# A change to a kernel

A Trainium2 kernel in Tile. Each change is traced through the code before it is run; then its result is given, and at the end why.

## The inputs

From the reference program:

~~~python
D_MODEL = 1024
BATCH = 1
SEQ = 256
DEPTH = 2
GRID_W = 64
CTX_LEN = 256
HEAD_DIM = 64
N_MIXERS = 4
GROUP_W = D_MODEL // N_MIXERS
MIX_W = N_MIXERS * GROUP_W
A_HEADS = GROUP_W // HEAD_DIM
A_KV_HEADS = A_HEADS // 2
WINDOW = 128
WIN_BLOCK = 128
B_HEADS = GROUP_W // HEAD_DIM
NB_ROWS = 8
NB_COLS = 16
NB_KEY_COLS = 2 * NB_COLS
CONV_W = 3
D_HEADS = GROUP_W // HEAD_DIM
SCAN_CHUNK = 64
LB_FLOOR = 1e-20
ROPE_THETA = 10000.0
AXIS_DIM = HEAD_DIM // 2
PEER_HEADS = 8
PEER_NKEYS = 128
PEER_EXPERTS = PEER_NKEYS * PEER_NKEYS
PEER_DQ = D_MODEL // 4
PEER_TOPK = 16
PEER_TOKEN_BLOCK = 128
N_MOD = 6
EPS = 1e-6
MASK_VALUE = -1e30
SPLIT_SIZES = (A_HEADS * HEAD_DIM, A_KV_HEADS * HEAD_DIM, A_KV_HEADS * HEAD_DIM,
               B_HEADS * HEAD_DIM, B_HEADS * HEAD_DIM, B_HEADS * HEAD_DIM,
               GROUP_W, GROUP_W, GROUP_W,
               GROUP_W, GROUP_W, GROUP_W, GROUP_W, GROUP_W)
IN_W = sum(SPLIT_SIZES)
_drawn_inputs = setup_inputs
def setup_inputs(seed: int = 0) -> dict:
    key = jax.random.key(seed)
    ks = jax.random.split(key, 21)
    nrm = lambda k, shape, s: jax.random.normal(k, shape, jnp.float32) * s
    return {
        'x': nrm(ks[0], (BATCH, SEQ, D_MODEL), 1.0),
        'c': nrm(ks[1], (BATCH, D_MODEL), 1.0),
        'ctx': nrm(ks[2], (BATCH, CTX_LEN, D_MODEL), 1.0),
        'c_ctx': nrm(ks[3], (D_MODEL,), 1.0),
        'w_mod': nrm(ks[4], (DEPTH, D_MODEL, N_MOD * D_MODEL), 0.5 * D_MODEL ** -0.5),
        'b_mod': nrm(ks[5], (DEPTH, N_MOD * D_MODEL), 0.02),
        'norm_mix': 1.0 + nrm(ks[6], (DEPTH, D_MODEL), 0.02),
        'norm_ffn': 1.0 + nrm(ks[7], (DEPTH, D_MODEL), 0.02),
        'w_in': nrm(ks[8], (DEPTH, D_MODEL, IN_W), D_MODEL ** -0.5),
        'conv_w': nrm(ks[9], (DEPTH, CONV_W, GROUP_W), CONV_W ** -0.5),
        'attn_sink': nrm(ks[10], (DEPTH, A_HEADS), 0.5),
        'na_rpb': nrm(ks[11], (DEPTH, B_HEADS, 2 * NB_ROWS - 1, 2 * NB_COLS - 1), 0.1),
        'lb_logits': nrm(ks[12], (DEPTH, GROUP_W), 0.5),
        'group_norm': 1.0 + nrm(ks[13], (DEPTH, MIX_W), 0.02),
        'w_out': nrm(ks[14], (DEPTH, MIX_W, D_MODEL), MIX_W ** -0.5),
        'peer_wq': nrm(ks[15], (DEPTH, D_MODEL, PEER_HEADS * PEER_DQ), D_MODEL ** -0.5),
        'peer_k1': nrm(ks[16], (DEPTH, PEER_NKEYS, PEER_DQ // 2), (PEER_DQ // 2) ** -0.5),
        'peer_k2': nrm(ks[17], (DEPTH, PEER_NKEYS, PEER_DQ // 2), (PEER_DQ // 2) ** -0.5),
        'peer_u': nrm(ks[18], (DEPTH, PEER_EXPERTS, D_MODEL), D_MODEL ** -0.5),
        'peer_v': nrm(ks[19], (DEPTH, PEER_EXPERTS, D_MODEL), PEER_HEADS ** -0.5),
        'final_norm': 1.0 + nrm(ks[20], (D_MODEL,), 0.02),
    }
def setup_inputs(seed=0):
    import zlib
    import numpy as np
    out = dict(_drawn_inputs(seed))
    spreads = {}
    factors = {'norm_mix': 4.002,
     'norm_ffn': 4.656,
     'attn_sink': 8.0,
     'na_rpb': 8.0,
     'group_norm': 4.936,
     'final_norm': 2.962}
    for name, (base, spread) in spreads.items():
        noise = np.random.default_rng([zlib.crc32(name.encode()), seed]).standard_normal(out[name].shape)
        drawn = base * np.exp(spread * noise) if base else spread * noise
        out[name] = jnp.asarray(drawn.astype(out[name].dtype))
    for name, factor in factors.items():
        out[name] = (out[name] * factor).astype(out[name].dtype)
    return out
~~~

## The kernel

This version passes the check below. Parts that the changes do not touch are left out, as marked.

~~~python
import math
from contextlib import ExitStack
import numpy as np
import concourse.bass as bass
import concourse.tile as tile
from concourse import mybir
F32 = mybir.dt.float32
F32R = mybir.dt.float32r
BF16 = mybir.dt.bfloat16
I32 = mybir.dt.int32
U32 = mybir.dt.uint32
U8 = mybir.dt.uint8
AF = mybir.ActivationFunctionType
ALU = mybir.AluOpType
AX = mybir.AxisListType
PSUM = bass.MemoryType.PSUM
DRAM = bass.MemoryType.DRAM
P = 128
D = 1024
KT = 8
C = 256
T = 512
DEPTH = 2
EPS = 1e-6
NEG = -1e30
LOG_FLOOR = math.log(1e-20)
NE = 128
NHEAD = 8
TOPK = 16
SIZES = (256, 128, 128, 256, 256, 256, 256, 256, 256, 256, 256, 256, 256, 256)
NAMES = ("aq", "ak", "av", "bq", "bk", "bv", "cx", "cb", "cc", "dq", "zf", "zb", "di", "dg")
SLABS = ("dq", "zf", "zb", "di", "aq", "akv", "bq", "bk", "bv", "cx", "cc", "cb", "dg")
WIDE = ("di", "bv", "dg")
LEVELS = (64, 32, 16, 8, 4, 2, 1)
REGIONS = ((0, 1, 16), (1, 2, 8), (2, 4, 5), (4, 8, 3), (8, 16, 1))
NCAND = sum((a1 - a0) * nb for a0, a1, nb in REGIONS)
SMALL = ([("cT", (KT, 2))]
         + [(f"{n}{l}", s) for l in range(DEPTH)
            for n, s in (("b_mod", (6, KT)), ("norm_mix", (KT,)), ("norm_ffn", (KT,)), ("group_norm", (KT,)),
                         ("conv_w", (2, 3)), ("sink", (4,)))]
         + [("fin", (KT,)), ("lb", (2, 2)), ("ident", (P,)), ("ones", (P,)), ("iota", (P,))])
FIRST = np.r_[0:D, D + 768:2 * D]
TABLES = "natural_log_exp_and_others"
ORDERS = (('d_z:0', 'd_z:1', 'd_q', 'd_in', 'consts', 'a_proj', 'd_level:0', 'd_level:5', 'd_level:4', 'd_level:2', 'd_level:1', 'd_level:3', 'd_level:6', 'd_states:0', 'd_level:7', 'a_attn:3', 'd_states:1', 'a_attn:0', 'b_q', 'd_out', 'a_attn:2', 'b_v', 'b_k', 'b_attn:3', 'a_attn:1', 'd_gate', 'b_attn:2', 'b_attn:0', 'd_norm', 'b_attn:1', 'c_x', 'c_c', 'a_norm', 'b_norm', 'c_b'), ('consts', 'd_z:0', 'd_in', 'd_z:1', 'd_q', 'a_proj', 'd_level:0', 'd_level:3', 'd_states:0', 'd_level:1', 'd_level:7', 'a_attn:2', 'd_level:4', 'a_attn:3', 'd_level:5', 'd_level:2', 'd_states:1', 'd_level:6', 'd_out', 'b_k', 'd_gate', 'b_v', 'b_q', 'b_attn:2', 'a_norm', 'b_attn:3', 'c_x', 'c_c', 'c_b', 'd_norm', 'b_norm'))
HIGH = ('ssvsssssssssvsssvsssvssssv', 'vvvvvvsvvvsssvvsvsvvsssssv')
LOW = ('vvvgvvgvgvgvvvgvvvgggvvggv', 'gvgvvvgvgvgvgggvvggvgvvggg')
FIRST_SLABS = (("zf", 0), ("zf", 1), ("zb", 0))
NSP0 = 36
HELD = (0, 2, 4, 6)
NROW = 5
LOOK = 4
SPQ = (1.0, 1.0)
SPG = (0.5, 4.0)
LKT = 2
LKV = 1
SPX = ((0, 2), (0, 0))
LOWQ = ('g', 'g')
LOWU = ('g', 'g')
LOWV = (("vv", "gg"), ("vv", "vv"))
GATED = (1, 4)
VALUES = (5, 0)
USTAGE = 0
MANUAL = {getattr(mybir.EngineType, e) for e in ("DVE", "Pool", "Activation", "PE")}
POOLS = "v"
PLAN = ((1, 0, 0, 0, 1, 0, 0, 4), (0, 0, 0, 0, 0, 1, 0, 1))
EARLY = (16,)
LATER = (0,)
EARLYB = 3
MANG = None
MODS0 = 60
NSP1 = 88
MODS1 = (5,)
TICK1 = (8, 4, 3)
ND = 3
SPLITG = ('f', 's')
def _columns():
    start = dict(zip(NAMES, np.cumsum((0,) + SIZES[:-1]).tolist()))
    cols = {n: np.arange(start[n], start[n] + s) for n, s in zip(NAMES, SIZES)}
    heads = cols["aq"].reshape(4, 64)
    cols["aq"] = heads[[0, 2, 1, 3]].reshape(-1)
    cols["akv"] = np.concatenate([cols["ak"], cols["av"]])
    return np.concatenate([cols[n] for n in SLABS])
def _constants():
    out = {}
    t = np.arange(C)
    inv = np.float32(10000.0) ** (-np.arange(0, 32, 2, dtype=np.float32) / np.float32(32))
# ... lines 87 to 102 left out
    i = np.arange(P)[None, :]
    lm = np.zeros((P, len(LEVELS) + 1, P), np.int32)
    for n, s in enumerate(LEVELS):
        lm[:, n] = (j // (2 * s) == i // (2 * s)) & ((j // s) != (i // s))
    lm[:, -1] = i == j
# ... lines 108 to 112 left out
def _rpb_index():
    qc = np.arange(64)
    win0 = np.clip(qc - 8, 0, 48)
    kc = np.arange(64)
    ok = (kc[None, :] >= win0[:, None]) & (kc[None, :] < win0[:, None] + 16)
    dcol = np.clip(kc[None, :] - qc[:, None], -15, 15) + 15
    r = np.arange(4)
    drow = r[None, :] - r[:, None] + 7
    return drow, dcol, ok
def _layout(inp):
    a = {}
    f = lambda v: np.ascontiguousarray(v)
    xT = np.concatenate([inp["ctx"][0], inp["x"][0]], 0).T
    a["xT"] = f(xT.reshape(KT, P, T).transpose(1, 0, 2))
    cT = np.stack([inp["c_ctx"], inp["c"][0]], -1)
    small = {"cT": cT.reshape(KT, P, 2).transpose(1, 0, 2)}
# ... lines 129 to 139 left out
    small["lb"] = inp["lb_logits"].reshape(DEPTH, 2, P).transpose(2, 1, 0)
    small["ident"] = np.eye(P, dtype=np.float32)
    small["ones"] = np.ones((P, P), np.float32)
    small["iota"] = np.tile(np.arange(P, dtype=np.float32), (P, 1))
    assert [(n, x.shape[1:]) for n, x in small.items()] == list(SMALL)
    a["small"] = f(np.concatenate([x.reshape(P, -1) for x in small.values()], 1))
    w = inp["w_in"][:, :, _columns()]
# ... lines 147 to 163 left out
class Kernel:
    def __init__(self, tc, A, out, dbg=None):
        self.tc, self.nc, self.A, self.out = tc, tc.nc, A, out
        self.dbg = dbg or (lambda *a: None)
        self.n = 0
        self.nsplit = 0
        self.nslab = 0
        self.nmm = 3
        self.shared = {}
    def nm(self, s):
        self.n += 1
        return f"{s}_{self.n}"
    def t(self, pool, shape, dt=F32, tag=None, bufs=None):
        pool, bufs = self.shared.get(tag, (pool, bufs))
        kw = {} if bufs is None else {"bufs": bufs}
        return pool.tile(shape, dt, tag=tag, name=self.nm(tag), **kw)
    def split(self, pool, w, tag, bufs, low="gpsimd", high="scalar"):
        nc = self.nc
        h = self.t(pool, list(w.shape), F32R, tag + "H", bufs)
        lo = self.t(pool, list(w.shape), F32R, tag + "L", bufs)
        if high == "scalar":
            nc.scalar.activation(h, w, AF.Copy)
        else:
            nc.vector.tensor_copy(h, w)
        e = nc.gpsimd if low == "gpsimd" else nc.vector
        e.tensor_tensor(lo, w, h.bitcast(F32), op=ALU.subtract)
        return h, lo
    def mm3(self, ps, lhs, rhs, start=True, stop=True, skip=False):
        nc = self.nc
        n = len(lhs)
        seq = [(lhs[k][m], rhs[k][0]) for k in range(n) for m in range(2)] + [(lhs[k][0], rhs[k][1]) for k in range(n)]
        for m, (x, y) in enumerate(seq):
            nc.tensor.matmul(ps, x, y, start=start and m == 0, stop=stop and m == len(seq) - 1, skip_group_check=skip)
# ... lines 197 to 207 left out
        self.ident, self.ones, self.iota = (self.small[n] for n in ("ident", "ones", "iota"))
# ... lines 209 to 215 left out
    def mixer_consts(self, pool):
        nc, A = self.nc, self.A
        m = self.t(pool, [P, len(LEVELS) + 1, P], I32, tag="big")
        nc.sync.dma_start(m, A["lmask"])
        self.lmask = self.t(pool, [P, len(LEVELS) + 1, P], U8, tag="lmask")
        nc.gpsimd.tensor_copy(self.lmask, m)
        self.cos = self.t(pool, [P, C], tag="cos")
        nc.sync.dma_start(self.cos, A["cos"])
        self.sin = self.t(pool, [P, C], tag="sin")
        nc.sync.dma_start(self.sin, A["sin"])
    def silu_c(self, pool):
        nc = self.nc
        c = self.small["cT"]
        a = self.t(pool, [P, KT, 2], tag="cv1")
        l1 = self.t(pool, [P, KT, 2], tag="cv2")
        self.sc = self.t(pool, [P, KT, 2], tag="silu_c")
        self.sigmoid(a, l1, c)
        nc.vector.tensor_tensor(self.sc, c, a, op=ALU.mult)
    def sigmoid(self, out, tmp, z, tmp2=None):
        nc = self.nc
        nc.scalar.activation(tmp, z, AF.Abs)
        nc.scalar.activation(tmp, tmp, AF.Exp, scale=-1.0)
        nc.scalar.activation(tmp, tmp, AF.Ln, bias=self.one)
        nc.vector.scalar_tensor_tensor(out, z, 0.0, tmp, op0=ALU.min, op1=ALU.subtract)
        nc.scalar.activation(out, out, AF.Exp)
    def silu_rows(self, pool, pspool, tag):
        nc = self.nc
        rows = self.t(pool, [P, 2, D], tag="silu_rows", bufs=1)
        for v in range(2):
            for h in range(2):
                ps = self.t(pspool, [P, 4, P], tag=tag)
                for k in range(4):
                    nc.tensor.matmul(ps[:, k, :], self.sc[:, h * 4 + k, v:v + 1].to_broadcast([P, P]), self.ident,
                                     start=True, stop=True)
                nc.scalar.activation(rows[:, v, h * 512:h * 512 + 512], ps.rearrange("p k n -> p (k n)"), AF.Copy)
        return rows
    def mod_rows(self, l, m, d, modt, rows, pool=None, tag="wraw", bufs=None, streams=(0, 1), junk=None):
        nc = self.nc
        w = self.t(pool, [P, KT, P], tag=tag, bufs=bufs).rearrange("p k n -> p (k n)")
        nc.sync.dma_start(w, self.A["w_modT"][l, m, d])
        for v in streams:
            j = self.t(junk, [P, T], tag="modj" if junk else "t2").bitcast(BF16)
            nc.vector.tensor_tensor_reduce(j, w, rows[:, v, :], 1.0, self.bmod[l][:, m, d:d + 1],
                                           op0=ALU.mult, op1=ALU.add, accum_out=modt[m][d // 4][:, d % 4, v:v + 1])
    def mod_first(self, c0, n, m, d0, modt, pool, pspool):
        nc = self.nc
        ws = []
# ... lines 263 to 268 left out
        ps = self.t(pspool, [2, 512], tag="mm")
# ... lines 270 to 276 left out
        nc.vector.tensor_tensor(modt[m][d0 // 4][:, d0 % 4:d0 % 4 + nd], pt[:, :nd], b, op=ALU.add)
    def fold_norm(self, modt, m, h, norm, v=0):
        x = modt[m][h][:, :, v:]
        self.nc.vector.scalar_tensor_tensor(x, x, 1.0, norm[:, h * 4:h * 4 + 4].unsqueeze(2).to_broadcast(list(x.shape)),
                                            op0=ALU.add, op1=ALU.mult)
    def rstd_from(self, out, ps, n, eng=None):
        nc = self.nc
        nc.scalar.activation(out, ps, AF.Ln, scale=1.0 / n, bias=self.eps)
        nc.scalar.activation(out, out, AF.Exp, scale=-0.5)
    def norm_start(self):
        self.sqsum = self.t(None, [P, T], tag="t2")
        self.rstd = self.t(None, [P, T], tag="rstd")
    def sumsq(self, k, c, psp, tag, eng=None):
        nc = self.nc
        if k == 0:
            nc.scalar.activation(self.sqsum[:, c], self.xT[:, k, c], AF.Square)
            return
        sq = self.t(None, [P, T], tag="t2")
        nc.scalar.activation(sq[:, c], self.xT[:, k, c], AF.Square)
        if k < KT - 1:
            (eng or nc.vector).tensor_tensor(self.sqsum[:, c], self.sqsum[:, c], sq[:, c], op=ALU.add)
        else:
            ps = self.t(psp, [P, T], tag=tag)
            nc.tensor.matmul(ps[:, c], self.ones, self.sqsum[:, c], start=True, stop=False)
            nc.tensor.matmul(ps[:, c], self.ones, sq[:, c], start=False, stop=True)
            self.rstd_from(self.rstd[:, c], ps[:, c], D)
    def norm_mod(self, lo, modt, msc, msh, wp):
        nc = self.nc
        H = self.t(None, [P, KT, T], F32R, tag="hH")
        L = self.t(None, [P, KT, T], F32R, tag="hL")
# ... lines 307 to 316 left out
        return H, L
    def halves(self, lo):
        return [(s, slice(max(lo, s * C), s * C + C)) for s in (1, 0) if lo < s * C + C]
    def resid(self, d, src, gate, s, c, off=0):
        x = src[:, c.start - off:c.stop - off]
        self.nc.vector.scalar_tensor_tensor(self.xT[:, d, c], x, gate[d // 4][:, d % 4, s:s + 1],
                                            self.xT[:, d, c], op0=ALU.mult, op1=ALU.add)
    def in_slab(self, l, name, ct):
        e = {"s": "scalar", "v": "vector", "g": "gpsimd"}
        n = self.nslab
        self.nslab += 1
        return self.w_slab(self.A["w_in"][l, SLABS.index(name) * 2 + ct], e[HIGH[l][n % len(HIGH[l])]],
                           (e[LOW[l][n % len(LOW[l])]],))
    def w_slab(self, src, high="vector", low=("gpsimd", "vector")):
        nc = self.nc
        w = self.t(None, [P, KT, P], tag="wraw")
        nc.sync.dma_start(w, src)
        self.nsplit += 1
        return self.split(None, w, "w", None, low=low[self.nsplit % len(low)], high=high)
    def proj(self, w, hx, lo, psp, cut=False):
        ps = self.t(psp, [P, T], tag="mm", bufs=self.nmm)
        for c in ([c for _, c in self.halves(lo)] if cut else [slice(lo, T)]):
            self.mm3(ps[:, c], [(w[0][:, k, :], w[1][:, k, :]) for k in range(KT)],
                     [(hx[0][:, k, c], hx[1][:, k, c]) for k in range(KT)])
        return ps
    def hgrn_lb(self, pool):
        nc = self.nc
        V = nc.vector
# ... lines 345 to 347 left out
        V.tensor_tensor(lg, lg, mx.unsqueeze(2).to_broadcast([P, 2, 2]), op=ALU.subtract)
# ... lines 349 to 354 left out
        V.tensor_tensor(lg, lg, ls.unsqueeze(2).to_broadcast([P, 2, 2]), op=ALU.subtract)
# ... lines 356 to 361 left out
        V.tensor_tensor(amc, a, c, op=ALU.subtract)
# ... lines 363 to 367 left out
    def gates(self, l, z, ct, k_out, G_out, rev, pool):
        nc = self.nc
        V, S = nc.vector, nc.scalar
# ... lines 371 to 373 left out
        S.activation(a, a, AF.Exp, scale=-1.0)
        S.activation(a, a, AF.Ln, bias=self.one)
        V.scalar_tensor_tensor(ls, z, 0.0, a, op0=ALU.min, op1=ALU.subtract)
        u = self.t(pool, [P, T], tag="t2")
        V.tensor_tensor(u, ls, z, op=ALU.subtract)
# ... lines 379 to 387 left out
        V.scalar_tensor_tensor(a, ls, amc, mx, op0=ALU.min, op1=ALU.subtract)
        S.activation(a, a, AF.Exp)
        S.activation(a, a, AF.Ln, bias=self.one)
        V.tensor_tensor(a, a, mx, op=ALU.add)
# ... lines 392 to 399 left out
        V, S, Gp = nc.vector, nc.scalar, nc.gpsimd
# ... lines 401 to 439 left out
    def hgrn_level(self, n, at, l, q, k, G, pool, psp):
        nc = self.nc
        V, S, Gp = nc.vector, nc.scalar, nc.gpsimd
# ... lines 443 to 445 left out
        KB = self.t(pool, [P, 2, T], tag="big")
        QB = self.t(pool, [P, 2, T], tag="big")
        if s == 0:
            Gp.tensor_tensor(KB[:, :, lo:], k[0][:, :, lo:], k[1][:, :, lo:], op=ALU.add)
            Q = q
        else:
# ... lines 452 to 469 left out
            Q = QB
        for t0 in range(lo // P, 4, 2):
# ... lines 472 to 478 left out
            for hh in range(2):
# ... lines 480 to 483 left out
                else:
                    V.copy_predicated(dst, self.lmask[:, n].unsqueeze(1).to_broadcast([P, 4, P]), src)
    def hgrn_out(self, at, di, dirs, psp):
        nc = self.nc
        def o(tt, hh):
# ... lines 489 to 501 left out
    def attention(self, name, l, qT, kx, kc, v, heads, tt, y, pool, psp, mask=None, sink=None):
        nc = self.nc
        V, S = nc.vector, nc.scalar
# ... lines 505 to 539 left out
        for h, (qi, ki, half, vc) in enumerate(heads):
# ... lines 541 to 543 left out
            PT = self.t(pool, [P, 4, P], tag="PT", bufs=2)
# ... lines 545 to 549 left out
    def group_norm(self, y, tts, pool):
        nc = self.nc
        lo = tts[0]
        ss = self.t(pool, [P, 4], tag="ss", bufs=2)
        for tt in tts:
            j = self.t(pool, [P, 256], tag="junk", bufs=1)
            nc.scalar.activation(j, y[:, tt, :], AF.Square, accum_out=ss[:, tt:tt + 1])
        rstd = self.t(pool, [P, 4], tag="rg", bufs=2)
        self.rstd_from(rstd[:, lo:], ss[:, lo:], 256)
        for tt in tts:
            nc.vector.tensor_scalar(y[:, tt, :], y[:, tt, :], rstd[:, tt:tt + 1], None, op0=ALU.mult)
    def y_split(self, l, k, src, lo, yT):
        gn = self.gn[l][:, k:k + 1]
        self.nc.scalar.activation(yT[0][:, k, lo:], src, AF.Copy, scale=gn)
        self.nc.vector.scalar_tensor_tensor(yT[1][:, k, lo:], src, gn, yT[0][:, k, lo:].bitcast(F32),
                                            op0=ALU.mult, op1=ALU.subtract)
    def group_out(self, l, g, y, tts, yT, psp):
        for ct in range(2):
            pt = self.t(psp, [P, T], tag="tr")
            for tt in tts:
                self.nc.tensor.transpose(pt[:, tt * P:(tt + 1) * P], y[:, tt, ct * P:(ct + 1) * P], self.ident)
            self.y_split(l, g * 2 + ct, pt[:, tts[0] * P:], tts[0] * P, yT)
    def mixers(self, l, modt, tick=None, pre=()):
        nc, A, tc = self.nc, self.A, self.tc
        V, S, Gp = nc.vector, nc.scalar, nc.gpsimd
        last = l == DEPTH - 1
        lo = C if last else 0
        tts = list(range(lo // P, 4))
        with ExitStack() as es:
            fp = es.enter_context(tc.tile_pool(name=f"fp{l}", bufs=1))
            psp = es.enter_context(tc.tile_pool(name=f"ps{l}", bufs=2, space=PSUM))
            hx = self.norm_mod(0, modt, 1, 0, fp)
            slabs = list(pre)
            def feat(name, ct, lo):
                w = slabs.pop(0) if slabs else self.in_slab(l, name, ct)
                b.nfeat += 1
                ps = self.proj(w, hx, lo, psp, last and b.nfeat <= 3)
                if tick:
                    ticks(1)
                return ps
            def rows(name, dst, scale=1.0, lo=0):
                for ct in range(2):
                    ps = feat(name, ct, lo)
                    S.activation(dst[:, ct, lo:], ps[:, lo:], AF.Copy, scale=scale)
# ... lines 594 to 607 left out
            def ticks(n):
                b.nslab += n
                tick(b.nslab)
            def tokens(ps, lo, out):
                x = self.t(fp, [P, T], tag="t2")
                S.activation(x[:, lo:], ps[:, lo:], AF.Copy)
                pt = self.t(psp, [P, 4, P], tag="tr")
                for tt in range(lo // P, 4):
                    nc.tensor.transpose(pt[:, tt, :], x[:, tt * P:(tt + 1) * P], self.ident)
                if out is not None:
                    V.tensor_copy(out, pt)
                return pt
# ... lines 620 to 622 left out
            def d_q():
                b.q = self.t(fp, [P, 2, T], tag="dq")
                rows("dq", b.q, lo=lo)
            def d_z(d):
                if d == 0:
                    self.cmask = self.t(fp, [P, T], tag="cmask")
                    nc.sync.dma_start(self.cmask, A["cmask"])
                kk = self.t(fp, [P, 2, T], tag=f"dk{d}")
                gg = self.t(fp, [P, 2, T], tag=f"dG{d}")
                for ct in range(2):
                    self.gates(l, feat(("zf", "zb")[d], ct, 0), ct, kk[:, ct, :], gg[:, ct, :], d == 1, fp)
                b.kd[d], b.Gd[d] = kk, gg
            def consts():
                self.mixer_consts(fp)
            def d_states(d):
                b.states[d] = self.hgrn_states(l, d, b.q, b.kd[d], b.Gd[d], b.di, fp, psp, fp)
            def d_in():
                b.di = self.t(fp, [P, 4, 256], tag="di")
                for n, ps in enumerate(wide("di", 0)):
                    S.activation(b.di[:, n * 2:n * 2 + 2], ps, AF.Copy)
            def d_level(n):
                if n == 0:
                    b.at = self.t(fp, [P, 2, 4, 2, P], tag="attnT")
                self.hgrn_level(n, b.at, l, b.q, b.kd, b.Gd, fp, psp)
            def d_out():
                of = self.hgrn_out(b.at, b.di, [b.states[0], b.states[1]], psp)
                b.yd = self.t(fp, [P, 4, 256], tag="yd")
                for tt in tts:
                    yv = b.yd[:, tt, :].rearrange("p (c h d) -> p h c d", c=2, h=2)
                    for hh in range(2):
                        V.tensor_copy(yv[:, hh], of(tt, hh))
            def d_gate():
                for n, ps in enumerate(wide("dg", lo)):
                    sg, tmp = [self.t(fp, [P, T], tag="t2").rearrange("p (t c) -> p t c", c=256) for _ in range(2)]
                    self.sigmoid(sg, tmp, ps)
                    V.tensor_tensor(sg, sg, ps, op=ALU.mult)
                    y = b.yd[:, lo // P + n * 2:lo // P + n * 2 + 2]
                    V.tensor_tensor(y, y, sg, op=ALU.mult)
            def d_norm():
                self.group_norm(b.yd, tts, fp)
# ... lines 663 to 676 left out
            def a_attn(tt):
                if not hasattr(b, "ya"):
                    b.ya = self.t(fp, [P, 4, 256], tag="ya")
                if tt >= 2:
                    amask = self.t(fp, [P, 2, T], tag="big")[:, 0, :]
                    nc.sync.dma_start(amask, A["amask"][:, tt - 2, :])
                heads = [(0, 0, 0, 0), (1, 0, 0, 0), (0, 0, 1, 64), (1, 0, 1, 64)]
                self.attention("a", l, b.aq, lambda ki: b.ak[:, ki, :], lambda ki: b.ak[:, ki, :C], b.av, heads, tt, b.ya,
                               fp, psp, mask=lambda h: amask, sink=self.sink[l])
            def a_norm():
                self.group_norm(b.ya, tts, fp)
            def b_q():
                b.bq = self.t(fp, [P, 2, T], tag="dk0")
                rows("bq", b.bq, 0.125, lo)
            def b_k():
                b.bk = self.t(fp, [P, 2, T], tag="dk1")
                rows("bk", b.bk)
            def b_v():
                b.bv = self.t(fp, [P, 4, 256], tag="dG0")
                for n, ps in enumerate(wide("bv", 0)):
                    S.activation(b.bv[:, n * 2:n * 2 + 2], ps, AF.Copy)
# ... lines 698 to 710 left out
            def b_norm():
                self.group_norm(b.yb, tts, fp)
            def c_x():
                b.u = self.t(fp, [P, 2, T], tag="big")
                rows("cx", b.u, lo=lo)
# ... lines 716 to 767 left out
    def top16(self, v, i, s, s2):
        V = self.nc.vector
        V.max(v[:, 0:8], s)
        V.max_index(i[:, 0:8], v[:, 0:8], s)
        V.match_replace(s2, v[:, 0:8], s, -3.0e38)
        V.max(v[:, 8:16], s2)
        V.max_index(i[:, 8:16], v[:, 8:16], s2)
    def chosen(self, tts, v, i, ts, eid, pool):
        nc = self.nc
        V, Gp = nc.vector, nc.gpsimd
# ... lines 778 to 808 left out
    def gates_of(self, ts, pool, after):
        V = self.nc.vector
        shape = list(ts.shape)
        te = self.t(pool, shape, tag="te", bufs=1)
        V.tensor_tensor(te, ts, ts[:, :, :, 0:1].to_broadcast(shape), op=ALU.subtract)
        with self.tc.issue_after(after):
            self.nc.scalar.activation(ts, te, AF.Exp)
        sm = self.t(pool, shape[:3], tag="gsum", bufs=1)
        V.tensor_reduce(sm, ts, axis=AX.X, op=ALU.add)
        V.reciprocal(sm, sm)
        V.tensor_tensor(ts, ts, sm.unsqueeze(3).to_broadcast(shape), op=ALU.mult)
    def slots(self, xs, pool, psp):
        pt = self.t(psp, [P, 4, P], tag="G")
        for n, x in enumerate(xs):
            self.nc.tensor.transpose(pt[:, n, :], x.rearrange("p h k -> p (h k)"), self.ident)
        sl = self.t(pool, [P, 3, P], tag="slots", bufs=3)
        self.nc.scalar.activation(sl, pt[:, :3], AF.Copy)
        return sl
    def split_gates(self, sl, pool):
        gh = self.t(pool, [P, P], F32R, tag="gH", bufs=1)
        self.nc.scalar.activation(gh, sl[:, 2], AF.Copy)
        g = self.t(pool, [P, 2, P], tag="gHL", bufs=2)
        self.nc.scalar.activation(g[:, 0], gh.bitcast(F32), AF.Copy)
        self.nc.vector.tensor_tensor(g[:, 1], sl[:, 2], g[:, 0], op=ALU.subtract)
        return g
    def gathered(self, l, gate, h2, idx, gates, gp, mods, modt):
        nc = self.nc
        V, S, Gp = nc.vector, nc.scalar, nc.gpsimd
        N = NHEAD * TOPK
# ... lines 838 to 843 left out
        def fetch():
            if todo:
                n, k = todo.pop()
                x = self.t(gp, [P, D], tag="row", bufs=NROW)
                if n == "m":
                    nc.sync.dma_start(x, self.A["w_modT"][k])
                else:
                    Gp.indirect_dma_start(out=x, out_offset=None, in_=rows[n],
                                          in_offset=bass.IndirectOffsetOnAxis(ap=idx[:, k:k + 1], axis=0))
                ring.append((n, k, x))
# ... lines 854 to 862 left out
        for _ in range(LOOK):
            fetch()
        yield
        acc = accp = None
# ... lines 867 to 912 left out
    def peer(self, l, mods, todo=()):
        nc, A, tc = self.nc, self.A, self.tc
        V, S, Gp = nc.vector, nc.scalar, nc.gpsimd
        last = l == DEPTH - 1
        modt = mods[l]
        lo = C if last else 0
        dl = C if last else P
# ... lines 920 to 923 left out
        with ExitStack() as es:
            cp = es.enter_context(tc.tile_pool(name=f"pc{l}", bufs=1))
            dp = es.enter_context(tc.tile_pool(name=f"pd{l}", bufs=1, space=DRAM))
            psp = es.enter_context(tc.tile_pool(name=f"pp{l}", bufs=2, space=PSUM))
# ... lines 928 to 930 left out
            def low(s):
                return tuple({"g": "gpsimd", "v": "vector"}[x] for x in s)
            def u_load(i, spilling=False):
                return [self.w_slab(A["uT"][l, i + e], "scalar", low(LOWU[l] if spilling else "g")) for e in range(2)]
            def u_pair(ws):
                ga = self.t(cp, [P, 2, n], tag="ga", bufs=3)
                for e, (wh, wl) in enumerate(ws):
                    ps = self.t(psp, [P, n], tag="S")
                    self.mm3(ps, [(wh[:, k, :], wl[:, k, :]) for k in range(KT)],
                             [(h2[0][:, k, dl:], h2[1][:, k, dl:]) for k in range(KT)])
                    self.gelu = S.activation(ga[:, e, :], ps, AF.Gelu_apprx_tanh)
                return ga
            def spill(upto):
                while self.spilled < min(upto, nsp):
                    i = self.spilled
                    self.spilled += 2
                    nc.sync.dma_start(sp_d[i:i + 2].rearrange("i j t -> j i t"), u_pair(u_load(i, True)))
            self.spilled = 0
            self.later = []
            with ExitStack() as e1:
                sp = e1.enter_context(tc.tile_pool(name=f"psm{l}", bufs=1))
                pgp = e1.enter_context(tc.tile_pool(name=f"pgp{l}", bufs=2, space=PSUM))
# ... lines 953 to 955 left out
                with tc.tile_pool(name=f"pq{l}", bufs=2) as qp:
# ... lines 957 to 984 left out
                    self.gates_of(ts[:, c], sp, self.gelu.ins)
                    if not last:
                        idx = self.t(cp, [P, NHEAD * TOPK], I32, tag="idx")
                        V.tensor_copy(idx, eid[:, 0].rearrange("p h k -> p (h k)"))
# ... lines 989 to 991 left out
                    jf = self.t(sp, [P, 4, NHEAD, TOPK], tag="jf")
                    c = slice(dts[0], 4)
                    V.tensor_copy(ei[:, c], eid[:, c])
                    V.tensor_scalar(ei[:, c], ei[:, c], 127, None, op0=ALU.bitwise_and)
                    V.tensor_copy(jf[:, c], ei[:, c])
                    Gp.tensor_tensor(eid[:, c], eid[:, c], jf[:, c], op=ALU.subtract)
                if not last:
                    work = self.gathered(l, modt[5], h2, idx, gates, cp, todo, mods)
                    self.gps, self.early = (pgp, "G"), True
                base += 2 * SPX[l][1]
                spill(base)
                with tc.tile_pool(name=f"pg{l}", bufs=1) as gp, (tc.manual_schedule(engines={getattr(mybir.EngineType, e) for e in MANG}) if MANG else ExitStack()):
                    sls = [self.slots((jf[:, tt], eid[:, tt], ts[:, tt]), gp, pgp) for tt in dts]
                    gs = [self.split_gates(sl, gp) for sl in sls] if "s" in SPLITG[l] else None
                    for n_tt, (tt, sl) in enumerate(zip(dts, sls)):
                        for b in range(4):
                            st = self.t(gp, [P, NE, 32], tag="gst", bufs=2)
                            for t0 in range(0, 32, 4):
                                x = b * 32 + t0
                                fast = SPLITG[l][x // 4 % len(SPLITG[l])] == "s"
                                xdt = F32R if fast else F32
                                X = self.t(gp, [P, 4, P], xdt, tag="X" if fast else "Xf", bufs=3)
                                if fast:
                                    pg = self.t(pgp, [P, 4, 2, P], tag="G2")
                                    Y = self.t(gp, [P, 4, 2, P], F32R, tag="Y", bufs=3)
# ... lines 1017 to 1021 left out
                                else:
                                    pg = self.t(pgp, [P, 4, P], tag="G")
                                    Y = self.t(gp, [P, 4, P], tag="Yf", bufs=3)
# ... lines 1025 to 1030 left out
                                if fast:
                                    for t in range(4):
                                        nc.tensor.matmul(pg[:, t].rearrange("p e i -> p (e i)"), X[:, t, :],
                                                         Y[:, t].rearrange("p e i -> p (e i)"), start=True, stop=True)
                                    gl = self.t(gp, [P, 4, P], tag="gl", bufs=2)
                                    S.activation(gl, pg[:, :, 1], AF.Copy)
                                    V.tensor_tensor(st[:, :, t0:t0 + 4], pg[:, :, 0].rearrange("p t i -> p i t"),
                                                    gl.rearrange("p t i -> p i t"), op=ALU.add)
                                else:
                                    for t in range(4):
                                        nc.tensor.matmul(pg[:, t, :], Y[:, t, :], X[:, t, :], start=True, stop=True)
                                    copy = S.activation(st[:, :, t0:t0 + 4], pg.rearrange("p t i -> p i t"), AF.Copy)
                                if t0 in LATER and not last:
                                    with tc.issue_after(copy.ins):
                                        for f in self.later:
                                            f()
                                    self.later = []
                                if t0 in EARLY and not last and (tt - dts[0]) * 4 + b >= EARLYB:
                                    next(work)
                            nc.sync.dma_start(Gd[:, (tt - dts[0]) * 4 + b], st)
                            spill(base + int(((tt - dts[0]) * 4 + b + 1) * SPG[l]) * 2)
                    spill(nsp)
            with ExitStack() as e2:
                vp = e2.enter_context(tc.tile_pool(name=f"pv{l}", bufs=2))
                pvp = e2.enter_context(tc.tile_pool(name=f"pvp{l}", bufs=2, space=PSUM))
                if last:
                    pacc = [self.t(pvp, [P, 2, C], tag=f"pa{b}", bufs=1) for b in range(4)]
                else:
                    held = {d: self.t(pvp, [P, T], tag=f"pa{d}", bufs=1) for d in HELD}
                    loose = [d for d in range(KT) if d not in held]
                    acc = {d: self.t(vp, [P, n], tag=f"acc{d}", bufs=1) for d in loose}
                    self.rows1 = self.silu_rows(vp, pvp, "V")
                    nc.sync.dma_start(self.rows_d, self.rows1[:, 1:])
                    self.gps, self.early = (pvp, "V"), False
                    for f in self.later:
                        f()
                order = list(range(nsp, NE, 2)) + list(range(0, nsp, 2))
                def u_stage(g):
                    if g >= len(order):
                        return
                    i = order[g]
                    if i >= nsp:
                        b.u[g] = u_load(i)
                    else:
                        b.ga[g] = self.t(cp, [P, 2, n], tag="ga", bufs=3)
                        nc.sync.dma_start(b.ga[g], sp_d[i:i + 2].rearrange("i j t -> j i t"))
                def score(g):
                    if g in b.u:
                        b.ga[g] = u_pair(b.u.pop(g))
                        b.gelu = self.gelu
                def v_load(g):
                    i = order[g]
                    if g % 2 == 0:
                        b.gt = self.t(vp, [P, n // 32, 4, 32], tag="gt")
                        nc.sync.dma_start(b.gt, Gd[:, :, i:i + 4, :])
                    b.w = [self.t(None, [P, KT, P], tag="wraw").rearrange("p k n -> p (k n)") for e in range(2)]
                    for e in range(2):
                        nc.sync.dma_start(b.w[e], A["v"][l, i + e])
                def gated(g):
                    ga = b.ga.pop(g)
                    gv = ga.rearrange("p e (b t) -> p e b t", t=32)
                    V.tensor_tensor(gv, gv, b.gt[:, :, g % 2 * 2:g % 2 * 2 + 2].rearrange("p b e t -> p e b t"), op=ALU.mult)
                    b.ah = self.t(vp, [P, 2, n], F32R, tag="ah")
                    b.al = self.t(vp, [P, 2, n], F32R, tag="al")
                    S.activation(b.ah, ga, AF.Copy)
                    b.gated = ga
                def gated_low(g):
                    V.tensor_tensor(b.al, b.gated, b.ah.bitcast(F32), op=ALU.subtract)
                def values(g):
                    b.vs = [self.split(vp, w, "v", 4, low={"v": "vector", "g": "gpsimd"}[LOWV[l][order[g] < nsp][e]])
                            for e, w in enumerate(b.w)]
                b = _Bag()
                b.u, b.ga = {}, {}
                last_u = max(g for g, i in enumerate(order) if i >= nsp)
                u_stage(0)
                v_load(0)
                score(0)
                u_stage(1)
                gated(0)
                gated_low(0)
                values(0)
                dcs = [slice(d * P, d * P + P) for d in range(KT)]
                local = lambda c: slice(c.start - dl, c.stop - dl)
                if not last:
                    e2.enter_context(tc.manual_schedule(engines=MANUAL))
                for g, i in enumerate(order):
                    ah, al, vs = b.ah, b.al, b.vs
                    left = len(order) - 1 - g
                    if left:
                        v_load(g + 1)
                        score(g + 1)
                        if g + 1 == last_u:
                            if last:
                                with tc.issue_after(b.gelu.ins):
                                    S.preload_act_table_set(TABLES)
                            else:
                                S.preload_act_table_set(TABLES)
                    def ahead(d):
                        if not left:
                            return
                        if d == GATED[0]:
                            gated(g + 1)
                        if d == GATED[1]:
                            gated_low(g + 1)
                        if d == USTAGE:
                            u_stage(g + 2)
                        if d == (VALUES[order[g + 1] < nsp]):
                            values(g + 1)
                    def mm(ps, d, c, **kw):
                        self.mm3(ps, [(vs[e][0][:, dcs[d]], vs[e][1][:, dcs[d]]) for e in range(2)],
                                 [(ah[:, e, c], al[:, e, c]) for e in range(2)], **kw)
                    if last:
                        if left == 0:
                            self.norm_start()
                        for d in range(KT):
                            mm(pacc[d // 2][:, d % 2, :], d, slice(0, n), start=g == 0 and d % 2 == 0, stop=left == 0,
                               skip=True)
                            ahead(d)
                            if left == 0:
                                V.scalar_tensor_tensor(self.xT[:, d, C:], pacc[d // 2][:, d % 2, :],
                                                       modt[5][d // 4][:, d % 4, 1:2], self.xT[:, d, C:],
                                                       op0=ALU.mult, op1=ALU.add)
                                self.sumsq(d, slice(C, T), psp, "S")
                    elif left:
                        for d in range(KT):
                            if d in held:
                                mm(held[d][:, dl:], d, slice(0, n), start=g == 0, stop=False, skip=True)
                            else:
                                ps = self.t(pvp, [P, T], tag="V")
                                mm(ps[:, dl:], d, slice(0, n))
                                if left < ND:
                                    for s, c in self.halves(dl):
                                        self.resid(d, ps, modt[5], s, c)
                                elif g == 0:
                                    V.tensor_copy(acc[d], ps[:, dl:])
                                else:
                                    V.tensor_tensor(acc[d], acc[d], ps[:, dl:], op=ALU.add)
                                if left == ND:
                                    for s, c in self.halves(dl):
                                        self.resid(d, acc[d], modt[5], s, c, dl)
                            ahead(d)
                            for _ in range(PLAN[g + 2 > last_u][d]):
                                next(work, None)
                    else:
                        for _ in work:
                            pass
                        self.norm_start()
                        for s, c in self.halves(dl):
                            for d in range(KT):
                                ps = held[d] if d in held else self.t(pvp, [P, T], tag="V")
                                mm(ps[:, c], d, local(c), start=d not in held, skip=d in held)
                                self.resid(d, ps, modt[5], s, c)
                                self.sumsq(d, slice(s * C, s * C + C), psp, "S")
    def run(self, stop=None):
        nc, A, tc = self.nc, self.A, self.tc
        V, S = nc.vector, nc.scalar
        with ExitStack() as es:
            cp = es.enter_context(tc.tile_pool(name="cp", bufs=1))
            S.preload_act_table_set(TABLES)
            for tag, bufs in (("wraw", 4), ("wH", 3), ("wL", 3), ("hH", 1), ("hL", 1), ("t2", 4), ("rstd", 1)):
                self.shared[tag] = (cp, bufs)
            self.consts(cp)
            self.xT = self.t(cp, [P, KT, T], tag="xT")
            self.silu_c(cp)
            fin = self.small["fin"]
# ... lines 1196 to 1198 left out
            with tc.tile_pool(name="sr", bufs=1) as srp:
                self.shared["big"] = (srp, 6)
                with tc.tile_pool(name="wm", bufs=1) as wm, tc.tile_pool(name="wmp", bufs=2, space=PSUM) as wmp:
                    rows = self.silu_rows(srp, wmp, "mm")
                    self.norm_start()
                    for h in range(2):
                        ks = slice(h * 4, h * 4 + 4)
                        nc.sync.dma_start(self.xT[:, ks], A["xT"][:, ks])
                        for k in range(h * 4, h * 4 + 4):
                            self.sumsq(k, slice(0, T), wmp, "mm", nc.gpsimd)
                    for h in range(2):
                        if h:
# ... lines 1211 to 1215 left out
                        self.fold_norm(mods[0], 1, h, self.nmix[0])
                        if not h:
                            self.mod_first(0, 512, 0, 0, mods[0], wm, wmp)
                            pre = [self.in_slab(0, n, ct) for n, ct in FIRST_SLABS]
                rest = [(m, d) for m in (2, 3, 4) for d in range(KT)]
                def tick(done):
                    while len(rest) > max(0, 24 - 4 * max(0, done - 8) // 3):
                        m, d = rest.pop(0)
                        self.mod_rows(0, m, d, mods[0], rows)
                        if m == 4 and d % 4 == 3:
                            self.fold_norm(mods[0], 4, d // 4, self.nffn[0])
                self.mixers(0, mods[0], tick, pre)
            dp = es.enter_context(tc.tile_pool(name="rd", bufs=1, space=DRAM))
            self.rows_d = self.t(dp, [P, 1, D], tag="rows_d")
            self.dbg("xT1_0", self.xT)
            if stop == "mix0":
                return
            todo = [(0, 5, d) for d in range(KT)] + [(1, m, d) for m in range(6) if m not in MODS1 for d in range(KT)]
            self.peer(0, mods, todo)
            self.dbg("xT2_0", self.xT)
            if stop == "peer0":
                return
            self.hgrn_lb(cp)
            with tc.tile_pool(name="big1", bufs=6) as bp:
                self.shared["big"] = (bp, 6)
                rows = self.t(bp, [P, 1, D], tag="rows1", bufs=1)
                nc.sync.dma_start(rows, self.rows_d)
                rest1 = [(m, d) for m in MODS1 for d in range(KT)]
                total = len(rest1)
                def tick1(done):
                    while len(rest1) > max(0, total - TICK1[1] * max(0, done - TICK1[0]) // TICK1[2]):
                        m, d = rest1.pop(0)
                        w = self.t(None, [P, KT, P], tag="wraw").rearrange("p k n -> p (k n)")
                        nc.sync.dma_start(w, A["w_modT"][1, m, d])
                        j = self.t(None, [P, T], tag="t2").bitcast(BF16)
                        V.tensor_tensor_reduce(j, w, rows[:, 0, :], 1.0, self.bmod[1][:, m, d:d + 1], op0=ALU.mult,
                                               op1=ALU.add, accum_out=mods[1][m][d // 4][:, d % 4, 1:2])
                        if m == 4 and d % 4 == 3:
                            self.fold_norm(mods[1], 4, d // 4, self.nffn[1], 1)
                self.mixers(1, mods[1], tick1)
# ... lines 1256 to 1258 left out
            with tc.tile_pool(name="fn", bufs=4) as fp:
# ... lines 1260 to 1267 left out
class _Alias:
    def __init__(self, pool, **names):
        self.pool, self.names = pool, names
    def tile(self, shape, dt, tag=None, **kw):
        kw.pop("bufs", None)
        return self.pool.tile(shape, dt, tag=self.names.get(tag, tag), **kw)
def kernel(**inputs):
# ... lines 1275 to 1279 left out
    A = {}
    feeds = {}
    for name, a in arrays.items():
        feeds[f"in_{name}_dram"] = a
        A[name] = nc.dram_tensor(f"in_{name}_dram", a.shape, mybir.dt.from_np(a.dtype), kind="ExternalInput").ap()
    out = nc.dram_tensor("out_0_dram", (P, KT, C), F32, kind="ExternalOutput").ap()
# ... lines 1286 to 1291 left out
~~~

## The check

Each version is built for the chip and then run in the instruction-level simulator with its race detector on. The run must end, and the outputs must be finite and agree with the reference within bounds. A version can fail by a data race, a semaphore race, a deadlock, NaN or inf, wrong values, a read of memory that it has not written, or a refusal by the build. The simulator fills memory that was never written with NaN and refuses most reads of bytes that still belong to an earlier tile. Tile gives a tile its slot at its first write; tiles of one tag take their slots in the order in which the code first writes them, while other ready work may be reordered; a deadlock over slots is found when the kernel is built. The race detector takes semaphore waits and drains, with what follows from them, as order. Queue order serves between TensorE's matmuls and transposes, except in the row-tile case below; on another engine it does not order a compute instruction's write after an earlier compute instruction's read, whatever the distance. It also counts as data races, when nothing orders them, two engines on one PSUM bank and 32-partition quadrant, reads included; two matmuls from different row tiles of one tiling mode into one bank and quadrant; and two Pool instructions in which different Q7 cores both read or both write the same 16 partitions, the cores being counted from each operand's start partition. A wait on an engine's compute instruction covers its earlier compute instructions. Most reads of SBUF or PSUM bytes last written under another tensor's name are refused, padding included.

## Change 1, to the kernel above

~~~diff
--- before.py
+++ after.py
@@ -46,7 +46,6 @@
 LOW = ('vvvgvvgvgvgvvvgvvvgggvvggv', 'gvgvvvgvgvgvgggvvggvgvvggg')
 FIRST_SLABS = (("zf", 0), ("zf", 1), ("zb", 0))
 NSP0 = 36
-HELD = (0, 2, 4, 6)
 NROW = 5
 LOOK = 4
 SPQ = (1.0, 1.0)
@@ -71,7 +70,6 @@
 NSP1 = 88
 MODS1 = (5,)
 TICK1 = (8, 4, 3)
-ND = 3
 SPLITG = ('f', 's')
 def _columns():
     start = dict(zip(NAMES, np.cumsum((0,) + SIZES[:-1]).tolist()))
@@ -1053,15 +1051,13 @@
             with ExitStack() as e2:
                 vp = e2.enter_context(tc.tile_pool(name=f"pv{l}", bufs=2))
                 pvp = e2.enter_context(tc.tile_pool(name=f"pvp{l}", bufs=2, space=PSUM))
-                if last:
-                    pacc = [self.t(pvp, [P, 2, C], tag=f"pa{b}", bufs=1) for b in range(4)]
-                else:
-                    held = {d: self.t(pvp, [P, T], tag=f"pa{d}", bufs=1) for d in HELD}
-                    loose = [d for d in range(KT) if d not in held]
-                    acc = {d: self.t(vp, [P, n], tag=f"acc{d}", bufs=1) for d in loose}
-                    self.rows1 = self.silu_rows(vp, pvp, "V")
+                taus = list(range(n // P))
+                taus = taus[-2:] + taus[:-2]
+                pacc = {(tau, h): self.t(pvp, [P, 512], tag=f"pa{tau}{h}", bufs=1) for tau in taus for h in range(2)}
+                if not last:
+                    self.rows1 = self.silu_rows(vp, psp, "S")
                     nc.sync.dma_start(self.rows_d, self.rows1[:, 1:])
-                    self.gps, self.early = (pvp, "V"), False
+                    self.gps, self.early = (psp, "S"), False
                     for f in self.later:
                         f()
                 order = list(range(nsp, NE, 2)) + list(range(0, nsp, 2))
@@ -1109,8 +1105,6 @@
                 gated(0)
                 gated_low(0)
                 values(0)
-                dcs = [slice(d * P, d * P + P) for d in range(KT)]
-                local = lambda c: slice(c.start - dl, c.stop - dl)
                 if not last:
                     e2.enter_context(tc.manual_schedule(engines=MANUAL))
                 for g, i in enumerate(order):
@@ -1136,51 +1130,40 @@
                             u_stage(g + 2)
                         if d == (VALUES[order[g + 1] < nsp]):
                             values(g + 1)
-                    def mm(ps, d, c, **kw):
-                        self.mm3(ps, [(vs[e][0][:, dcs[d]], vs[e][1][:, dcs[d]]) for e in range(2)],
-                                 [(ah[:, e, c], al[:, e, c]) for e in range(2)], **kw)
-                    if last:
-                        if left == 0:
-                            self.norm_start()
-                        for d in range(KT):
-                            mm(pacc[d // 2][:, d % 2, :], d, slice(0, n), start=g == 0 and d % 2 == 0, stop=left == 0,
-                               skip=True)
-                            ahead(d)
-                            if left == 0:
-                                V.scalar_tensor_tensor(self.xT[:, d, C:], pacc[d // 2][:, d % 2, :],
-                                                       modt[5][d // 4][:, d % 4, 1:2], self.xT[:, d, C:],
-                                                       op0=ALU.mult, op1=ALU.add)
-                                self.sumsq(d, slice(C, T), psp, "S")
-                    elif left:
-                        for d in range(KT):
-                            if d in held:
-                                mm(held[d][:, dl:], d, slice(0, n), start=g == 0, stop=False, skip=True)
-                            else:
-                                ps = self.t(pvp, [P, T], tag="V")
-                                mm(ps[:, dl:], d, slice(0, n))
-                                if left < ND:
-                                    for s, c in self.halves(dl):
-                                        self.resid(d, ps, modt[5], s, c)
-                                elif g == 0:
-                                    V.tensor_copy(acc[d], ps[:, dl:])
-                                else:
-                                    V.tensor_tensor(acc[d], acc[d], ps[:, dl:], op=ALU.add)
-                                if left == ND:
-                                    for s, c in self.halves(dl):
-                                        self.resid(d, acc[d], modt[5], s, c, dl)
-                            ahead(d)
+                    seq = [(tau, h, e, m) for tau in taus for e in range(2) for m in range(3) for h in range(2)]
+                    for x, (tau, h, e, m) in enumerate(seq):
+                        nc.tensor.matmul(pacc[tau, h], (ah, ah, al)[m][:, e, tau * P:(tau + 1) * P],
+                                         vs[e][m == 1][:, h * 512:h * 512 + 512], start=g == 0 and e == m == 0,
+                                         stop=left == 0 and e == 1 and m == 2, skip_group_check=True)
+                        d = (x + 1) * KT // len(seq) - 1
+                        if d == x * KT // len(seq) - 1:
+                            continue
+                        ahead(d)
+                        if not last and left:
                             for _ in range(PLAN[g + 2 > last_u][d]):
                                 next(work, None)
-                    else:
-                        for _ in work:
-                            pass
-                        self.norm_start()
-                        for s, c in self.halves(dl):
-                            for d in range(KT):
-                                ps = held[d] if d in held else self.t(pvp, [P, T], tag="V")
-                                mm(ps[:, c], d, local(c), start=d not in held, skip=d in held)
-                                self.resid(d, ps, modt[5], s, c)
-                                self.sumsq(d, slice(s * C, s * C + C), psp, "S")
+                if not last:
+                    for _ in work:
+                        pass
+                self.norm_start()
+                f = {}
+                for tau in taus:
+                    f[tau] = self.t(vp, [P, D], tag="vH", bufs=4)
+                    for h in range(2):
+                        dst = f[tau][:, h * 512:h * 512 + 512]
+                        if h:
+                            V.tensor_copy(dst, pacc[tau, h])
+                        else:
+                            S.activation(dst, pacc[tau, h], AF.Copy)
+                for s, c in self.halves(dl):
+                    for d in range(KT):
+                        ps = self.t(psp, [P, T], tag="S")
+                        for tau in sorted(taus):
+                            at = dl + tau * P
+                            if c.start <= at < c.stop:
+                                nc.tensor.transpose(ps[:, at:at + P], f[tau][:, d * P:(d + 1) * P], self.ident)
+                        self.resid(d, ps, modt[5], s, c)
+                        self.sumsq(d, slice(s * C, s * C + C), psp, "S")
     def run(self, stop=None):
         nc, A, tc = self.nc, self.A, self.tc
         V, S = nc.vector, nc.scalar
~~~

### Trace

1. The hunks in order.
 - `HELD` and `ND` are deleted; both were constants of the value accumulation.
 - Setup in `e2`: `held`, `loose`, `acc` and the old `pacc` go. New are `taus` and `pacc[(tau, h)]`, `[P, 512]` F32 tiles in `pvp`, one tag each. `silu_rows` and `self.gps` move from (`pvp`, "V") to (`psp`, "S").
 - `dcs` and `local` go.
 - The main loop: operands are swapped, so tokens become the output partitions and model columns the free dimension; `ahead` and `work` are driven from `x`.
 - The tail: `work` is drained, banks are copied to `f[tau]` (tag "vH"), transposed back through "S", then `resid` and `sumsq` run.

2. PSUM space. Layer 0 has `lo = 0` and `dl = P = 128`, and the token count is 512 - 128 = 384 (the line setting `n` is left out, but `local(c)` for 128..512 gave 0..384). Thus `taus` = [0,1,2], reordered to [1,2,0]; pacc takes 3 x 2 = 6 banks. "S" has 2 slots of one bank. Total 8 of 8. Could `psp` hold another tag? The earlier version used 4 held + 2 "V" + `psp` in the same place, which leaves at most 2 banks for `psp`, so it does not. Layer 1: n = 256, `taus` = [0,1], four banks as before. `silu_rows` asks `[P, 4, P]` = 2048 bytes, one bank, so "S" does not grow. It fits exactly.

3. Matmul operands. `(ah, ah, al)[m][:, e, tau*P:(tau+1)*P]` is [128 experts, 128 tokens], F32R. `vs[e][m == 1][:, h*512:h*512+512]` is [128 experts, 512], F32R: `values` splits `b.w`, which is `[P, 1024]` after the rearrange. The output is [128 tokens, 512] fp32, one bank, the limit the Trainium skill gives for one matmul in its PSUM page. Both operands start at partition 0 with K = 128, so there is one row tile.

4. The terms. m = 0 gives ah·vH, m = 1 ah·vL, m = 2 al·vH. That is the same set as `mm3`: (lhs hi, lo) with rhs hi, then lhs hi with rhs lo. Each (tau, h) meets e = 0,1 and m = 0,1,2: six products per g, as before. No product is lost.

5. Accumulation flags. `start=g == 0 and e == m == 0` is true once for each bank, at g = 0, e = 0, m = 0. Does another group's start clear this one's bits? Each (tau, h) has its own tag and bank; two live tiles never share one, and the PSUM page says the clear covers only the bank of the output. The h alternation therefore does no harm. `stop` falls on left = 0, e = 1, m = 2, the last product of each bank.

6. The `ahead` counter. Layer 0: 36 entries. x = 0: (8//36) - 1 = -1 equals 0 - 1, so it continues. x = 4: 40//36 - 1 = 0 against 32//36 - 1 = -1, so d = 0. x = 17: 144//36 - 1 = 3 against 136//36 - 1 = 2, so d = 3. x = 35: d = 7. The quotient rises by at most one per step, so each d of 0..7 comes once. Layer 1: 24 entries, d = 0 at x = 2, d = 7 at x = 23. So `u_stage`, `gated`, `gated_low` and `values` are each called once per g, and `gated` (d = 1) still precedes `gated_low` (d = 4).

7. Does `ahead` replace operands in mid-iteration? `values(g+1)` sets `b.vs`, while the loop uses `ah, al, vs` taken at its top. "vH" and "vL" have 4 slots: two for g, two for g+1. "ah" and "al" have `bufs=2` from `vp`. The g+1 splits need the slots of g-1, whose matmuls are all earlier in PE order. No cycle arises, in the manual order of layer 0 either.

8. Names rebound by the new loops include `x, tau, h, e, m, d, f, s, c, ps`. The nested functions use `g` as a parameter, except `ahead`, which reads the loop's `g`, and `order`, `left`, `n`, `dl`, `b`; `n`, `dl` and `b` are not rebound. `for f in self.later` precedes `f = {}`. Nothing is captured wrongly.

9. "S" now serves `score`, `silu_rows` and the generator. Could it deadlock over slots? `score(g+1)` writes e = 0, issues its gelu, writes e = 1, issues its gelu; `u_pair` shows each read immediately after its write in code order. One free slot suffices for that. `silu_rows` also copies each tile out before the next. `gathered` is partly left out, including its use of `self.gps`; a tile kept over a yield would leave one slot, which still serves `score`. Two tiles kept over a yield would block it, but no printed line shows that, and "V" also had two slots shared with the loose columns' tiles. The point stays a residue, not a fault.

10. Draining `work`. Formerly this happened before the last group's matmuls; now it comes after them and before `resid`. `modt[5]` is filled through `todo`, whose first entries are (0, 5, d), and every `resid` of the tail now follows `for _ in work: pass`. The removed early `resid` at `left <= ND` was the one with the tighter need. In layer 1 `work` is guarded by `not last`.

11. The `f` tiles. `f[tau] = self.t(vp, [P, D], tag="vH", bufs=4)` is F32 in slots formerly holding F32R tiles of the same 4096 bytes. Layer 0 takes three. The slots hold groups last-1 and last; all their readers are matmuls (and the low split) earlier in code, so the slots come free. Is every byte written under the new name? h = 0 writes columns 0..511 by `S.activation`, h = 1 writes 512..1023 by `V.tensor_copy`; transposes read d·128..d·128+127 for d = 0..7, all inside. The two copies read different banks, so ScalarE and VectorE do not collide.

12. The transposes. `at = dl + tau * P`. Layer 0: 128, 256, 384. `halves(128)` gives (1, 256..512) and (0, 128..256): s = 1 takes taus 1 and 2, s = 0 takes tau 0. Layer 1: at = 256, 384; only s = 1. `resid` reads `ps[:, c]` with off = 0, precisely the columns written. Input and `self.ident` are both F32, as in `tokens`. Several transposes into one bank accumulate nothing, so their clears are harmless.

13. `resid` takes one PSUM input, one SBUF input and a `[P, 1]` pointer; legal for VectorE. For layer 1 s = 1 picks column 1, which equals the removed `1:2`. The PE write and the VectorE read of one "S" tile are ordered by Tile's tile dependency, and the next d uses the other slot.

14. `sumsq` follows each `resid` on the same columns; k = 0 writes `sqsum[:, c]` first, k = 7 takes an "S" tile for the ones matmul with start then stop. `norm_start` runs once and both halves write disjoint columns of `sqsum` and `rstd`. "t2" has four slots: one held by `sqsum`, the others rotate.

15. SBUF: `acc` (4 x 1536 bytes) leaves and `f` reuses "vH"; nothing grows. Whether a left-out line names `HELD` or `ND` cannot be seen; their printed uses are all removed.

16. Weighing: no step reached a fault. The riskiest new access is the reuse of "vH" for `f` with the transpose back, closed by `dst = f[tau][:, h * 512:h * 512 + 512]` over both h and by `at = dl + tau * P`. The full 8 banks close at exactly 8. The remaining doubt is how unseen `gathered` lines use "S". The forecast is a pass.

Verdict before the run: it passes the check (chance of passing: 86 in 100).

### Result

The version passed the check. It also gave the right result on a Trainium2 chip.

## Why change 1 passed

A near version read memory that it had not written, or went out of bounds:

~~~text
RuntimeError: Attempt to read data for sbuf tensor rstd_2908_15409 (id: 2457) accessed memory that's potentially conflicting with
  - rstd_588_2705 (line 177, 
~~~

From that version to this one:

~~~diff
--- before.py
+++ after.py
@@ -1151,5 +1151,5 @@
                     f[tau] = self.t(vp, [P, D], tag="vH", bufs=4)
                     for h in range(2):
-                        dst = f[tau].bitcast(F32)[:, h * 512:h * 512 + 512]
+                        dst = f[tau][:, h * 512:h * 512 + 512]
                         if h:
                             V.tensor_copy(dst, pacc[tau, h])
@@ -1164,5 +1164,5 @@
                                 nc.tensor.transpose(ps[:, at:at + P], f[tau][:, d * P:(d + 1) * P], self.ident)
                         self.resid(d, ps, modt[5], s, c)
-                        self.sumsq(d, c, psp, "S")
+                        self.sumsq(d, slice(s * C, s * C + C), psp, "S")
     def run(self, stop=None):
         nc, A, tc = self.nc, self.A, self.tc
~~~

The easiest place to break was the statistics at the tail. `norm_start` takes a new "rstd" tile, and "rstd" has one slot, so the bytes still belong to the previous tile until `rstd_from` writes them under the new name.

In layer 0, `dl` is 128. `halves(128)` yields (1, 256..512) and (0, 128..256). The tokens updated by the tail's `resid` are therefore 128..511, but `mixers(1, ...)` opens with `self.norm_mod(0, modt, 1, 0, fp)`, whose first argument asks for columns from 0. Its body is left out, so that it is the reader is likely.

`self.sumsq(d, slice(s * C, s * C + C), psp, "S")` writes 256..511 and then 0..255, covering all 512 columns. The first 128 columns of `xT` are only left alone by the tail's `resid`, and `work` is drained before `sumsq`, so their sums are valid.

The near version passed `c`, so columns 0..127 of the new tile were never written. Its message, which names the tiles but not the columns, fits that: a read of `rstd_2908_15409` potentially conflicts with the older `rstd_588_2705`. The deciding rule, in the check and the message, is that most reads of bytes last written under another tile's name are refused. The passing kernel's layer 0 branch carried the same full slice. In layer 1, `c` is already 256..512, so the two forms agree.

The trace in hindsight. The forecast was right. Step 14 decides the real risk and states it wrongly: "`sumsq` follows each `resid` on the same columns". In layer 0 with s = 0, `resid` takes 128..256 and `sumsq` takes 0..256; that difference keeps "rstd" whole. The step never asked who writes columns 0..127 for the next layer, and step 16 put the risk at "vH" instead. Step 9 rested on left-out lines of `gathered`; the build and run settle that no slot deadlock arises with "S". Step 2's count of 6 + 2 banks holds.

To carry over. When a tail that recomputes a single-slot statistics tile is rewritten over a partial column range, compare the columns written under the new name with the columns its next consumer reads, not with the columns updated nearby.
